# A change to a kernel

A Trainium2 kernel in Tile. Each change is traced through the code before it is run; then its result is given, and at the end why.

## The inputs

From the reference program:

~~~python
D_MODEL = 1024
BATCH = 1
SEQ = 2048
DEPTH = 1
DEC_BATCH = 8
DEC_SEQ = 16
PAST_LEN = 1024
CHUNK = 64
D_SSM = D_MODEL // 2
SSM_CH = 16
SSM_GROUPS = D_SSM // SSM_CH
SSM_STATE = 64
D_ATTN = D_MODEL - D_SSM
HEAD_DIM = 64
N_HEADS = D_ATTN // HEAD_DIM
PAST_CHUNKS = 8
BAND = PAST_CHUNKS + 1
REL_CLIP = 128
N_REL = 2 * REL_CLIP + 1
EPS = 1e-6
NEG_INF = -1e30
DT_MIN = 1e-3
DT_MAX = 1e-1
SPLITS = [D_SSM, 2 * D_SSM, 2 * D_SSM + D_ATTN, 2 * D_SSM + 2 * D_ATTN, 2 * D_SSM + 3 * D_ATTN]
D_IN = 2 * D_SSM + 4 * D_ATTN
kernel_name = "hymba_s5_chunkband_stream_step"
_drawn_inputs = setup_inputs
def setup_inputs(seed: int = 0) -> dict:
    key = jax.random.key(seed)
    ks = jax.random.split(key, 24)
    f32 = jnp.float32
    kv_rows = min(PAST_CHUNKS * CHUNK, PAST_LEN)
    nrm = lambda k, shp: jax.random.normal(k, shp, f32)
    a_im_base = math.pi * jnp.arange(SSM_STATE, dtype=f32)
    return {
        "x_prompt": nrm(ks[0], (BATCH, SEQ, D_MODEL)),
        "x_sample": nrm(ks[1], (DEC_BATCH, DEC_SEQ, D_MODEL)),
        "cache_k": nrm(ks[2], (DEPTH, DEC_BATCH, kv_rows, N_HEADS, HEAD_DIM)),
        "cache_v": nrm(ks[3], (DEPTH, DEC_BATCH, kv_rows, N_HEADS, HEAD_DIM)),
        "state_ssm_re": 0.1 * nrm(ks[4], (DEPTH, DEC_BATCH, SSM_GROUPS, SSM_STATE)),
        "state_ssm_im": 0.1 * nrm(ks[5], (DEPTH, DEC_BATCH, SSM_GROUPS, SSM_STATE)),
        "norm_gain": 1.0 + 0.05 * nrm(ks[6], (DEPTH, D_MODEL)),
        "w_in": nrm(ks[7], (DEPTH, D_MODEL, D_IN)) * D_MODEL ** -0.5,
        "ssm_a_re": -0.5 + 0.01 * nrm(ks[8], (DEPTH, SSM_GROUPS, SSM_STATE)),
        "ssm_a_im": a_im_base + 0.01 * nrm(ks[9], (DEPTH, SSM_GROUPS, SSM_STATE)),
        "ssm_b_re": nrm(ks[10], (DEPTH, SSM_GROUPS, SSM_STATE, SSM_CH)) * (2 * SSM_CH) ** -0.5,
        "ssm_b_im": nrm(ks[11], (DEPTH, SSM_GROUPS, SSM_STATE, SSM_CH)) * (2 * SSM_CH) ** -0.5,
        "ssm_c_re": nrm(ks[12], (DEPTH, SSM_GROUPS, SSM_CH, SSM_STATE)) * SSM_STATE ** -0.5,
        "ssm_c_im": nrm(ks[13], (DEPTH, SSM_GROUPS, SSM_CH, SSM_STATE)) * SSM_STATE ** -0.5,
        "ssm_d": nrm(ks[14], (DEPTH, SSM_GROUPS, SSM_CH)),
        "ssm_log_dt": jax.random.uniform(ks[15], (DEPTH, SSM_GROUPS), f32, math.log(DT_MIN), math.log(DT_MAX)),
        "w_glu": nrm(ks[16], (DEPTH, D_SSM, 2 * D_SSM)) * D_SSM ** -0.5,
        "q_norm_gain": 1.0 + 0.05 * nrm(ks[17], (DEPTH, HEAD_DIM)),
        "k_norm_gain": 1.0 + 0.05 * nrm(ks[18], (DEPTH, HEAD_DIM)),
        "rel_bias": 0.1 * nrm(ks[19], (DEPTH, N_HEADS, N_REL)),
        "w_out": nrm(ks[20], (DEPTH, D_MODEL, D_MODEL)) * D_MODEL ** -0.5,
    }
def setup_inputs(seed=0):
    import zlib
    import numpy as np
    out = dict(_drawn_inputs(seed))
    spreads = {}
    factors = {'ssm_a_re': 3.896,
     'ssm_c_re': 4.059,
     'ssm_c_im': 3.899,
     'q_norm_gain': 8.0,
     'rel_bias': 8.0}
    for name, (base, spread) in spreads.items():
        noise = np.random.default_rng([zlib.crc32(name.encode()), seed]).standard_normal(out[name].shape)
        drawn = base * np.exp(spread * noise) if base else spread * noise
        out[name] = __import__('jax').numpy.asarray(drawn.astype(out[name].dtype))
    for name, factor in factors.items():
        out[name] = (out[name] * factor).astype(out[name].dtype)
    return out
~~~

## The kernel

This version passes the check below. Parts that the changes do not touch are left out, as marked.

~~~python
import math
from contextlib import ExitStack
import concourse.bass as bass
import concourse.tile as tile
from concourse import mybir
F32 = mybir.dt.float32
F32R = mybir.dt.float32r
I32 = mybir.dt.int32
AF = mybir.ActivationFunctionType
OP = mybir.AluOpType
AX = mybir.AxisListType
PSUM = bass.MemoryType.PSUM
DRAM = bass.MemoryType.DRAM
NT = 17
TILES = [16] + list(range(16))
NG, CH, NS = 32, 16, 64
# ... lines 17 to 20 left out
NH, HD = 8, 64
EPS = 1e-6
GB = 4
# ... lines 24 to 26 left out
def fv(ap):
    return ap.bitcast(F32)
def ap_of(t, offset, pat):
    return bass.AP(tensor=t.tensor, offset=t.offset + offset, ap=pat)
class Build:
    def __init__(self, tc, I, O):
        self.tc, self.nc, self.I, self.O = tc, tc.nc, I, O
        self.flags = {}
        self.stacks = []
    def pool(self, st, name, bufs=1, side="left", space=None):
# ... lines 37 to 41 left out
        return st.enter_context(self.tc.tile_pool(**kw))
    def consts(self, st):
        nc, I = self.nc, self.I
# ... lines 45 to 48 left out
        self.u_d = d.tile([NT * 128, 512], F32, name="u_d")
# ... lines 50 to 52 left out
        self.vp_d = d.tile([2048, NH, 2, 64], F32, name="vp_d")
        self.vs_d = d.tile([128, 512], F32, name="vs_d")
        self.ga_d = d.tile([NT * 128, 512], F32, name="ga_d")
        self.gs_d = d.tile([NT * 128, 512], F32, name="gs_d")
        self.mt_d = d.tile([NT, 128, 8, 128], F32, name="mt_d")
# ... lines 58 to 64 left out
        self.nhalf = c.tile([128, 8], F32, name="nhalf")
        nc.vector.memset(self.nhalf, -0.5)
# ... lines 67 to 70 left out
        self.kgrow = c.tile([128, 64], F32, name="kgrow")
# ... lines 72 to 74 left out
        self.ksd = d.tile([128, 4, 128], F32, name="ksd")
        self.qsd = d.tile([128, 4, 128], F32, name="qsd")
    def late_consts(self):
        nc, I = self.nc, self.I
# ... lines 79 to 82 left out
        nc.sync.dma_start(self.kgrow, ap_of(I["k_norm_gain"], 0, [[0, 128], [1, 64]]))
        self.bias_line()
    PASSES = [("u", "k"), ("v", "q"), ("ga", "gs")]
    NAMES = ["u", "gs", "q", "k", "v", "ga"]
    NR = 5
    def open_fg(self, st):
        self.wp = self.pool(st, "w")
        self.hp = self.pool(st, "h", bufs=2)
        self.ev = self.pool(st, "ev", bufs=2)
        I = self.I
        self.chunks = []
        for ps in range(3):
            for gi in range(2):
                c = 512 * self.NAMES.index(self.PASSES[ps][gi])
                self.chunks += [((ps, gi, k), I["w_in"][128 * k:128 * k + 128, c:c + 512], k) for k in range(8)]
        for f in (1, 0):
            self.chunks += [((3, f, k), I["w_glu"][128 * k:128 * k + 128, 512 * f:512 * f + 512], None) for k in range(4)]
        for f in (0, 1):
            self.chunks += [((4, f, k), I["w_out"][128 * k:128 * k + 128, 512 * f:512 * f + 512], None) for k in range(8)]
        self.raws = {}
        self.W = {}
        self.step = 0
# ... lines 105 to 110 stand in the diff
            self.nc.sync.dma_start(raw, self.chunks[n][1])
            self.raws[n] = raw
    def conv_w(self):
        nc = self.nc
        n = self.nconv
        self.nconv += 1
        key, _, k = self.chunks[n]
        raw = self.raws.pop(n)
        hi = self.wp.tile([128, 512], F32R, tag="whi", name="whi", bufs=16)
        lo = self.wp.tile([128, 512], F32R, tag="wlo", name="wlo", bufs=16)
        if k is None:
            nc.scalar.activation(out=hi, in_=raw, func=AF.Copy)
            nc.vector.tensor_sub(lo, raw, fv(hi))
        else:
            gcol = self.gain[:, k:k + 1]
            nc.scalar.activation(out=hi, in_=raw, func=AF.Copy, scale=gcol)
            nc.vector.scalar_tensor_tensor(lo, raw, gcol, fv(hi), op0=OP.mult, op1=OP.subtract)
        self.W[key] = (hi, lo)
        self.load_w(n + self.NR)
    def due(self, start, gap, n):
        self.cq += [start + gap * j for j in range(n)]
    def tick(self):
        self.step += 1
# ... lines 134 to 144 stand in the diff
        mm(z, a, whi, start=first, stop=False)
        mm(z, a, wlo, start=False, stop=False)
        mm(z, b, whi, start=False, stop=last)
    def inproj(self):
        nc, I, tc = self.nc, self.I, self.tc
        wp, hp, ev = self.wp, self.hp, self.ev
# ... lines 151 to 157 stand in the diff
            if i >= len(seq):
                return
            ps, t = seq[i]
            raw = hp.tile([128, 8, 128], F32, tag="xraw", name="xraw", bufs=1)
            w = 8 // parts
            for j in range(parts):
                nc.sync.dma_start(raw[:, w * j:w * j + w], I["xT"][t][:, w * j:w * j + w])
# ... lines 165 to 169 left out
            if ps == 0:
                xt = xp.tile([128, 1024], F32, tag="xtok", name="xtok")
                nc.sync.dma_start(xt, x3[t])
            XR[i] = raw, xt
        def sumsq(i):
            t = seq[i][1]
            xt = XR.pop(i)[1]
            if xt is not None:
                nc.scalar.activation(out=xt, in_=xt, func=AF.Square, accum_out=self.ss[:, t:t + 1])
                r = self.rstd[:, t:t + 1]
                nc.gpsimd.tensor_scalar(r, self.ss[:, t:t + 1], 1.0 / 1024, EPS, op0=OP.mult, op1=OP.add)
                nc.gpsimd.tensor_tensor(out=r, in0=r, in1=self.nhalf[:, 0:1], op=OP.pow)
                nc.gpsimd.tensor_scalar(self.hrstd[:, t:t + 1], r, 0.5, None, op0=OP.mult)
            dma_h(i + 1)
        def split_h(i, parts=1):
            raw = XR[i][0]
            hi = hp.tile([128, 8, 128], F32R, tag="hhi", name="hhi")
            lo = hp.tile([128, 8, 128], F32R, tag="hlo", name="hlo")
            w = 8 // parts
            for j in range(parts):
                c = slice(w * j, w * j + w)
                nc.scalar.activation(out=hi[:, c], in_=raw[:, c], func=AF.Copy)
                nc.vector.tensor_sub(lo[:, c], raw[:, c], fv(hi[:, c]))
                if parts > 1:
# ... lines 194 to 246 stand in the diff
                gcol = (self.kg2 if g == "k" else self.qg2)[:, 0:1]
# ... lines 248 to 263 stand in the diff
            o = ev.tile([128, 512], F32, tag="plain", name="plain")
# ... lines 265 to 272 stand in the diff
        while self.nconv < 16:
            self.conv_w()
            if self.nconv == 8:
                sumsq(0)
            if self.nconv == 10:
                self.late_consts()
        for ps in range(3):
            for ti, t in enumerate(TILES):
                last = ti == NT - 1
                if last:
                    self.due(self.step + 4, 1.25, 16 if ps < 2 else 8)
                for gi in range(2):
                    g = passes[ps][gi]
                    z = self.psm.tile([128, 512], F32, tag="mm", name="z")
                    for k in range(8):
                        self.busy = bool(self.cq)
                        self.mm3(z, hs[0][:, k], hs[1][:, k], W[ps, gi, k], k == 0, k == 7)
                        if gi == 0 and k == 1:
                            if ps == 2 and last:
                                while not self.flags.get("y"):
                                    yield 500
                                self.glu_load(0)
                            else:
                                nxt = conv_h(ps * NT + ti + 1)
                        self.tick()
                        if ps == 2 and last and gi == 1 and k == 3:
                            self.glu_tr(0)
# ... lines 300 to 311 stand in the diff
        k = pool.tile([128, w], F32, tag="ek", name="ek")
        r = pool.tile([128, w], F32, tag="er", name="er")
        p = pool.tile([128, w], F32, tag="ep", name="ep")
        ki = pool.tile([128, w], I32, tag="eki", name="eki")
        l2e = 1.4426950408889634
# ... lines 317 to 319 left out
        ts(k, k, MAGIC, None, op0=OP.subtract)
# ... lines 321 to 329 left out
        stt(out, p, 1.0, fv(ki), op0=OP.add, op1=OP.mult)
    def s5(self):
        nc, I, tc = self.nc, self.I, self.tc
# ... lines 333 to 336 left out
        ps = self.pool(st, "s5ps", side="right", space=PSUM)
# ... lines 338 to 344 left out
        X = cp.tile([128, NG, CH], F32, name="X")
        Xs = cp.tile([128, NG, CH], F32, name="Xs")
        PB = cp.tile([128, 1280], F32, name="PB")
        C1 = PB[:, 0:512].rearrange("p (g h) -> p g h", g=NG)
        C2 = PB[:, 512:1024].rearrange("p (g h) -> p g h", g=NG)
        h0 = PB[:, 1024:1280].rearrange("p (g b) -> p g b", g=NG)
        ArD = cp.tile([128, NG, 9], F32, name="ArD")
        AiD = cp.tile([128, NG, 9], F32, name="AiD")
        ArS = cp.tile([128, NG, 9], F32, name="ArS")
        AiS = cp.tile([128, NG, 9], F32, name="AiS")
        cb = cp.tile([128, NG, 32], F32, name="cb")
        sb = cp.tile([128, NG, 32], F32, name="sb")
        AH0 = cp.tile([128, NG, NB], F32, name="AH0")
        AH0s = cp.tile([128, NG, NB], F32, name="AH0s")
        rho = cp.tile([128, NG], F32, name="rho")
        FINp = cp.tile([128, NG], F32, name="FINp")
# ... lines 361 to 379 left out
        are, aim, ldt = PA[:, 0:32], PA[:, 32:64], PA[:, 64:96]
# ... lines 381 to 387 left out
        tt(lr, dt, are, op=OP.mult)
# ... lines 389 to 401 left out
        ll, a, ra, e, th, tl = tiny("ll"), tiny("a"), tiny("ra"), tiny("e"), tiny("th"), tiny("tl")
# ... lines 403 to 410 left out
        tt(th, a, e, op=OP.add)
        ts(th, th, MAGIC12, MAGIC12, op0=OP.add, op1=OP.subtract)
        tt(tl, a, th, op=OP.subtract)
# ... lines 414 to 417 left out
        for lo, n, base, step in ((0, 9, 0, 1), (9, 16, 8, 8), (25, 16, 0, 128)):
# ... lines 419 to 463 left out
        ts(nr, ArD[:, :, 1], 1.0, None, op0=OP.subtract)
        tt(den, are, are, op=OP.mult)
# ... lines 466 to 469 left out
        tt(fr, nr, are, op=OP.mult)
# ... lines 471 to 473 left out
        tt(fi, A1i, are, op=OP.mult)
        tt(t0, nr, aim, op=OP.mult)
        tt(fi, fi, t0, op=OP.subtract)
# ... lines 477 to 479 left out
        shc = [128, NG, CH]
        T1 = pp.tile(shc, F32, name="T1")
        frb = fr[:, :, None].to_broadcast(shc)
        fib = fi[:, :, None].to_broadcast(shc)
        tt(X, B1, frb, op=OP.mult)
        tt(T1, B2, fib, op=OP.mult)
        tt(X, X, T1, op=OP.add)
# ... lines 487 to 489 left out
        tt(Xs, Xs, T1, op=OP.subtract)
        yield 500
        shb = [128, NG, NB]
        T2 = pp.tile(shb, F32, name="T2")
        a8 = ArD[:, :, 8:9].to_broadcast(shb)
        i8 = AiS[:, :, 8:9].to_broadcast(shb)
# ... lines 496 to 500 left out
        tt(AH0s, AH0s, T2, op=OP.subtract)
        yield 500
        pst.close()
        while not self.flags.get("u"):
            yield None
        mp = self.pool(st, "s5m", side="right", bufs=2)
        Tm = []
        for i in range(2):
            t = cp2 = mp.tile([128, GB, 128], F32, name=f"T{i}", bufs=1)
# ... lines 510 to 516 stand in the diff
            sha = [128, GB, 9, CH]
            ca = mp.tile(sha, F32, tag="CA", name="CA", bufs=3)
            tmp = mp.tile(sha, F32, tag="btmp", name="btmp", bufs=1)
            tt(ca, C1[:, gs, None, :].to_broadcast(sha), ArS[:, gs, :, None].to_broadcast(sha), op=OP.mult)
            tt(tmp, C2[:, gs, None, :].to_broadcast(sha), AiD[:, gs, :, None].to_broadcast(sha), op=OP.mult)
            tt(ca, ca, tmp, op=OP.subtract)
            CA[b] = ca
            shv = [128, GB, 8, CH]
            vb = mp.tile(shv, F32, tag="bt", name="VBp", bufs=1)
            tmp2 = mp.tile(sha, F32, tag="btmp", name="btmp", bufs=1)
            t2 = tmp2[:, :, 0:8]
            tt(vb, X[:, gs, None, :].to_broadcast(shv), ArD[:, gs, 7::-1, None].to_broadcast(shv), op=OP.mult)
            tt(t2, Xs[:, gs, None, :].to_broadcast(shv), AiS[:, gs, 7::-1, None].to_broadcast(shv), op=OP.mult)
            tt(vb, vb, t2, op=OP.add)
            VBp[b] = vb
        def build_b(b):
            gs = slice(b * GB, (b + 1) * GB)
            pv = ps.tile([128, GB, 128], F32, tag="ut", name="pv")
            for g in range(GB):
                nc.tensor.transpose(pv[:, g], VBp[b][:, g].rearrange("p j h -> p (j h)"), self.ident)
            vb = mp.tile([128, GB, 128], F32, tag="VB", name="VB")
            nc.scalar.activation(out=vb, in_=pv, func=AF.Copy)
            VB[b] = vb
        def build_c(b):
            pk = ps.tile([16, GB, 128], F32, tag="ut", name="pk")
# ... lines 542 to 552 stand in the diff
        U, P, UT, HP = {}, {}, {}, {}
        def load_u(b, i):
            c0, n = BLK[i]
            u = mp.tile([128, L, GB * CH], F32, tag="U", name="U", bufs=3)
            nc.sync.dma_start(u[0:n], u4[c0:c0 + n, :, b * GB * CH:(b + 1) * GB * CH])
            U[b, i] = u
        def perm_u(b, i):
            n = BLK[i][1]
            u = U.pop((b, i))
            o = mp.tile([128, GB, L, CH], F32, tag="P", name="P")
            src = u[0:n].rearrange("p j (g h) -> p g j h", g=GB)
            nc.scalar.activation(out=o[0:n], in_=src, func=AF.Copy)
            P[b, i] = o.rearrange("p g j h -> p g (j h)")
        def step_a(b, i):
            c0, n = BLK[i]
            if i == 0:
                UT[b] = mp.tile([128, GB, 272], F32, tag="UT", name="UT")
                HP[b] = mp.tile([128, GB, 273], F32, tag="HP", name="HP")
                nc.vector.memset(HP[b][:, :, 0:1], 0.0)
                nc.vector.tensor_copy(HP[b][:, :, 257:273].rearrange("p g (b k) -> p g b k", k=2)[:, :, :, 0],
                                      h0[:, b * GB:(b + 1) * GB, :])
            p = ps.tile([128, GB, 128], F32, tag="ut", name="ut")
            o = P.pop((b, i))
            for g in range(GB):
                nc.tensor.transpose(p[:, g, 0:n], o[0:n, g], self.ident[0:n, 0:n])
            nc.scalar.activation(out=UT[b][:, :, c0:c0 + n], in_=p[:, :, 0:n], func=AF.Copy)
        def feed(n):
            def blk(m):
                return m // 3, m % 3
            if n + 3 < 3 * NBATCH:
                load_u(*blk(n + 3))
            if n + 1 < 3 * NBATCH:
                perm_u(*blk(n + 1))
            if n < 3 * NBATCH:
                step_a(*blk(n))
        def tables(q):
            sh = [128, 16, 16]
            co = mp.tile(sh, F32, tag="cos", name="cos", bufs=4)
            si = mp.tile(sh, F32, tag="sin", name="sin", bufs=4)
            tmp = mp.tile(sh, F32, tag="ttmp", name="ttmp", bufs=1)
            def bb(x):
                return x[:, q, None, 0:16].to_broadcast(sh)
            def aa(x):
                return x[:, q, 16:32, None].to_broadcast(sh)
            gtt(out=co, in0=aa(cb), in1=bb(cb), op=OP.mult)
            gtt(out=tmp, in0=aa(sb), in1=bb(sb), op=OP.mult)
            gtt(out=co, in0=co, in1=tmp, op=OP.subtract)
            tmp = mp.tile(sh, F32, tag="ttmp", name="ttmp", bufs=1)
            gtt(out=si, in0=aa(sb), in1=bb(cb), op=OP.mult)
            gtt(out=tmp, in0=aa(cb), in1=bb(sb), op=OP.mult)
            gtt(out=si, in0=si, in1=tmp, op=OP.add)
            return co.rearrange("p a b -> p (a b)"), si.rearrange("p a b -> p (a b)")
        VV, TB, GG = {}, {}, {}
# ... lines 606 to 609 left out
        def step_swap(b, g):
            v = VV[b, g]
            vs = mp.tile([128, 272], F32, tag="vs", name="vs")
            nc.scalar.activation(out=vs[0:64], in_=v[64:128], func=AF.Copy)
            nc.scalar.activation(out=vs[64:128], in_=v[0:64], func=AF.Copy)
            VV[b, g] = v, vs
        def step_rot(b, g):
            q = b * GB + g
            v, vs = VV.pop((b, g))
            co, si = TB.pop(q)
            t1 = mp.tile([128, 256], F32, tag="t1", name="t1", bufs=1)
            t2 = mp.tile([128, 256], F32, tag="t2", name="t2", bufs=1)
            G = mp.tile([128, 256], F32, tag="G", name="G")
            tt(t1, co, v[:, 0:256], op=OP.mult)
            hp = HP[b][:, g, 257:273].rearrange("p (b k) -> p b k", k=2)
            v2 = v[:, 256:272].rearrange("p (b k) -> p b k", k=2)
            vs2 = vs[:, 256:272].rearrange("p (b k) -> p b k", k=2)
            x8 = mp.tile([128, NB], F32, tag="x8", name="x8")
            tt(t2, si, vs[:, 0:256], op=OP.mult)
            tt(hp[:, :, 1], v2[:, :, 0], AH0[:, q], op=OP.add)
            tt(t1, t1, t2, op=OP.add)
            stt(FINs[:, :, q], hp[:, :, 1], ArD[:, q, 8:9], v2[:, :, 1], op0=OP.mult, op1=OP.add)
            nc.vector.tensor_tensor_scan(G, rho[:, q:q + 1].to_broadcast([128, 256]), t1, 0.0, op0=OP.mult, op1=OP.add)
# ... lines 633 to 635 left out
        def step_gs(b, g):
            G, co, si = GG[b, g]
            Gs = mp.tile([128, 256], F32, tag="Gs", name="Gs", bufs=1)
            nc.scalar.activation(out=Gs[0:64], in_=G[64:128], func=AF.Copy)
            nc.scalar.activation(out=Gs[64:128], in_=G[0:64], func=AF.Copy)
            GG[b, g] = G, Gs, co, si
        def step_h(b, g):
            q = b * GB + g
            G, Gs, co, si = GG.pop((b, g))
            t3 = mp.tile([128, 256], F32, tag="t1", name="t1", bufs=1)
            t4 = mp.tile([128, 256], F32, tag="t2", name="t2", bufs=1)
            tt(t3, co, G, op=OP.mult)
            tt(t4, si, Gs, op=OP.mult)
            tt(HP[b][:, g, 1:257], t3, t4, op=OP.subtract)
            nc.vector.tensor_copy(FINp[:, q:q + 1], HP[b][:, g, 256:257])
        def step_c(b, i):
            c0, n = BLK[i]
            p = ps.tile([128, GB, 128], F32, tag="y", name="y", bufs=2)
            h0c = c0 if i < 2 else 257
            for g in range(GB):
                nc.tensor.matmul(p[0:n, g], UT[b][:, g, c0:c0 + n], Tm[b % 2][:, g], start=True, stop=False)
                nc.tensor.matmul(p[0:n, g], HP[b][:, g, h0c:h0c + n],
                                 CA[b][:, g, 1:9].rearrange("p j h -> p (j h)"), start=False, stop=True)
# ... lines 659 to 664 stand in the diff
            load_u(0, n)
        build_a(0)
        TB[0] = tables(0)
        TB[1] = tables(1)
        yield 4 * SL
        perm_u(0, 0)
# ... lines 671 to 681 stand in the diff
                if sl < 4:
                    step_b1(b, sl)
                    step_swap(b, sl)
                    q = b * GB + sl
                    if q + 2 < NG:
# ... lines 687 to 698 stand in the diff
                        build_b(b + 1)
                        yield SL
# ... lines 701 to 712 stand in the diff
        nc.vector.tensor_copy(of, pf)
        nc.scalar.dma_start(self.O["rp"], of[:, 0:64])
        nc.scalar.dma_start(self.O["ip"], of[:, 64:128])
        for i in range(2):
            pf = ps.tile([128, 128], F32, tag="ut", name="pf2")
            nc.tensor.transpose(pf, FINs[:, 4 * i:4 * i + 4].rearrange("p b g -> p (b g)"), self.ident)
            of = mp.tile([128, 128], F32, tag="bt", name="of2", bufs=1)
            nc.vector.tensor_copy(of, pf)
            nc.scalar.dma_start(self.O["rs"][128 * i:128 * i + 128], of[:, 0:64])
            nc.scalar.dma_start(self.O["is"][128 * i:128 * i + 128], of[:, 64:128])
        yield 300
        self.flags["y"] = True
        st.close()
    def bias_line(self):
        nc, I = self.nc, self.I
# ... lines 728 to 733 left out
        nc.vector.tensor_scalar(rl[:, 0:511], rr[:, 0:1].to_broadcast([NH, 511]), -1.0, None, op0=OP.mult)
# ... lines 735 to 739 left out
    def decode(self):
        nc, I = self.nc, self.I
        st = ExitStack()
        p = self.pool(st, "dec", side="right", bufs=2)
        ps = self.pool(st, "decps", side="right", space=PSUM)
# ... lines 745 to 747 left out
        nc.sync.dma_start(kts, self.ksd)
        qbd = p.tile([128, 4, NB, 32], F32, name="qbd", bufs=1)
        nc.gpsimd.memset(qbd, 0.0)
        for s in range(2):
            r = slice(64 * s, 64 * s + 64)
            nc.sync.dma_start(qbd[r, :, :, 16 * s:16 * s + 16].rearrange("p m b i -> p (m b) i"),
                              self.qsd[r].rearrange("p m (b i) -> p (m b) i", b=NB))
        m0 = p.tile([128, 1], F32, name="m0", bufs=1)
        m1 = p.tile([128, 1], F32, name="m1", bufs=1)
        nc.vector.tensor_reduce(m0, self.ident.rearrange("p (m s i) -> p s m i", m=4, s=2)[:, 0], axis=AX.XY, op=OP.add)
        nc.vector.tensor_scalar(m1, m0, -1.0, 1.0, op0=OP.mult, op1=OP.add)
        KV, SM, PT = {}, {}, {}
# ... lines 760 to 769 stand in the diff
            r0 = 2048 + 16 * b
            nc.sync.dma_start(vn, self.vs_d[16 * b:16 * b + 16, :])
            nc.sync.dma_start(ga, ap_of(self.ga_d, r0 * 512, [[64, NH], [512, 16], [1, 64]]))
            KV[b] = vc, vn, ga
        def qk(b):
            kc = KC.pop(b)
            s = ps.tile([128, 2, 512], F32, tag="s", name="s")
            for m in range(4):
# ... lines 778 to 780 left out
                nc.tensor.matmul(o[:, 0, 0:264], q, kc[:, m, 0:264], start=True, stop=True, tile_position=tp)
                nc.tensor.matmul(o[:, 1, 0:248], q, kc[:, m, 264:512], start=True, stop=True, tile_position=tp)
# ... lines 783 to 786 left out
            nc.vector.tensor_tensor_reduce(out=sn.rearrange("p (a k) -> p a k", a=2), in0=s[:, :, 0:264],
                                           in1=Dn.rearrange("p (a k) -> p a k", a=2), scale=1.0, scalar=3e38,
                                           op0=OP.add, op1=OP.min, accum_out=mn[:, 0:1])
            SM[b] = sn, mn
        def soft(b):
            sn, mn = SM[b]
            pr = p.tile([128, 528], F32, tag="pr", name="pr")
            nc.scalar.activation(out=pr, in_=sn, func=AF.Exp, scale=-1.0, bias=mn[:, 0:1], accum_out=mn[:, 1:2])
# ... lines 795 to 798 left out
        def tr(b):
            pr, mn = SM[b]
            t = ps.tile([128, 8, 128], F32, tag="pt", name="pt")
# ... lines 802 to 805 left out
            nc.scalar.activation(out=o[:, 0:4], in_=t[:, 0:4], func=AF.Copy)
            nc.vector.tensor_copy(o[0:16, 4], t[0:16, 4])
            PT[b] = o
        def pv(b):
            vc, vn, ga = KV.pop(b)
            t = PT.pop(b)
            pr, mn = SM.pop(b)
            o = ps.tile([128, 128], F32, tag="o", name="o")
# ... lines 814 to 846 left out
        t = ps.tile([128, 8, 128], F32, tag="pt", name="pt")
# ... lines 848 to 854 left out
    def attention(self):
        nc, I = self.nc, self.I
        st = ExitStack()
        p = self.pool(st, "att", side="right", bufs=2)
        ps = self.pool(st, "attps", side="right", space=PSUM)
        NP = 8
        sub = nc.gpsimd.tensor_tensor
        KS, Q, VB, BI, GA = {}, {}, {}, {}, {}
        S, PR, PT, SUM, OT, GT = {}, {}, {}, {}, {}, {}
# ... lines 864 to 869 left out
        for m, P in units:
# ... lines 871 to 881 left out
        def load(n):
            m, g, B, u = jobs[n]
            cols = slice(256 * B, 256 * B + 256)
            def rows(src, x):
                return src[x, 128 * m:128 * m + 128, cols].rearrange("(s d) t -> d s t", s=2)
            if (g, m) not in KS:
                KS[g, m] = p.tile([128, 2, width], F32R, tag="ks", name="ks")
# ... lines 889 to 901 left out
        def load_ga(u):
            m, P = u
            ga = p.tile([128, 2, 128], F32, tag="ga", name="ga", bufs=3)
            nc.sync.dma_start(ga, self.ga_d[256 * P:256 * P + 256, 128 * m:128 * m + 128]
                              .rearrange("(t p) e -> p t e", p=128))
            GA[u] = ga
        def span(i):
            return max(0, i - 4), i + 1
        def qk(x):
            m, P, s, a = x
            i = 2 * P + a
# ... lines 913 to 915 left out
            ps_s = ps.tile([128, 2, 512], F32, tag="s", name="s")
            ks = KS[grp[P], m][:, s]
            key = 128 * k0 - 256 * base[grp[P]]
            for bank, (c0, w) in enumerate(parts):
                for j, qq in enumerate(Q[m, P]):
                    nc.tensor.matmul(ps_s[:, bank, 0:w], qq[:, s, 128 * a:128 * a + 128],
                                     ks[:, key + c0:key + c0 + w], start=(j == 0), stop=(j == 1))
# ... lines 923 to 930 left out
            nc.vector.tensor_tensor_reduce(out=o, in0=i0, in1=i1, scale=1.0, scalar=3e38, op0=OP.add, op1=OP.min,
                                           accum_out=mn)
            S[x] = sn, mn, n
        def soft(x):
            m, P, s, a = x
            sn, mn, n = S.pop(x)
            if (m, P) not in SUM:
                SUM[m, P] = p.tile([128, 2, 2], F32, tag="sum", name="sum", bufs=3)
            nc.scalar.activation(out=sn[:, 0:n], in_=sn[:, 0:n], func=AF.Exp, scale=-1.0, bias=mn,
                                 accum_out=SUM[m, P][:, a, s:s + 1])
            PR[x] = sn
        def tr(x):
            m, P, s, a = x
            k0, k1 = span(2 * P + a)
            pr = PR.pop(x)
            t = ps.tile([128, 8, 128], F32, tag="pt", name="pt")
            for k in range(k1 - k0):
                nc.tensor.transpose(t[:, k], pr[:, 128 * k:128 * k + 128], self.ident)
            if a == 0:
                PT[m, P, s] = (p.tile([128, 6, 2, 128], F32R, tag="pth", name="pth"),
                               p.tile([128, 6, 2, 128], F32R, tag="ptl", name="ptl"))
            j = k0 - (2 * P - 4)
# ... lines 953 to 959 stand in the diff
            w0 = 2 * P - 4
            kts = [2 * P] + [k for k in range(max(0, w0), 2 * P + 2) if k != 2 * P]
            hl = PT.pop(x)
            for n, k in enumerate(kts):
                a0, a1 = (0, 1) if k == w0 else ((1, 2) if k == 2 * P + 1 else (0, 2))
                w = VB[grp[P], m, k // 2][:, k % 2, s, :]
                for j, t in enumerate(hl):
                    nc.tensor.matmul(o[:, a0:a1], w, t[:, k - w0, a0:a1, :], start=(n == 0 and j == 0),
                                     stop=(n == len(kts) - 1 and j == 1), skip_group_check=True)
            if s == 0:
                OT[m, P] = p.tile([128, 2, 128], F32, tag="ot", name="ot")
# ... lines 971 to 977 stand in the diff
            nc.vector.reciprocal(out=sm, in_=sm)
            g4 = g.rearrange("p t (s d) -> p t s d", s=2)
            nc.gpsimd.tensor_tensor(out=g4, in0=g4, in1=sm[:, :, :, None].to_broadcast([128, 2, 2, 64]), op=OP.mult)
            GT[u] = g
        def gate_b(u):
            m, P = u
            g = GT.pop(u)
            t = self.pst.tile([128, 2, 128], F32, tag="tr", name="tg")
            for a in range(2):
# ... lines 987 to 998 stand in the diff
            nj += 1
        load_ga(units[0])
        yield 5 * SL
        N = len(subs)
        for i in range(N + 8):
            if i < N:
                x = subs[i]
                ui = i // 4
                m, P = units[ui]
                while not self.flags.get(("ga", 2 * P + 1)):
# ... lines 1009 to 1029 stand in the diff
                if lastu and r in (0, 2) and nb < len(heads):
                    bias(heads[nb])
                    nb += 1
                if r == 1 and ui + 1 < len(units):
                    load_ga(units[ui + 1])
                if ui + 1 < len(units):
                    while nj < need[ui + 1] and need[ui + 1] - nj > 1 - r:
                        load(nj)
                        nj += 1
        self.flags["att"] = True
        st.close()
    def glu_load(self, t):
        if t >= NT:
            return
        y = self.ev.tile([128, 512], F32, tag="zs", name="y")
        self.nc.sync.dma_start(y, self.y_d[128 * t:128 * t + 128])
        self.GY[t] = y
    def glu_tr(self, t):
        nc = self.nc
        y = self.GY.pop(t)
        pt = self.pst.tile([128, 4, 128], F32, tag="tr", name="ty")
        for k in range(4):
            nc.tensor.transpose(pt[:, k], y[:, 128 * k:128 * k + 128], self.ident)
        hi = self.hp.tile([128, 8, 128], F32R, tag="hhi", name="yh")
        lo = self.hp.tile([128, 8, 128], F32R, tag="hlo", name="yl")
        nc.scalar.activation(out=hi[:, 0:4], in_=pt, func=AF.Copy)
        nc.vector.tensor_tensor(out=lo[:, 0:4], in0=pt, in1=fv(hi[:, 0:4]), op=OP.subtract)
        self.GY[t] = hi, lo
    GY = {}
    def glu(self):
        nc = self.nc
        W, Z = self.W, {}
        def out(t):
            ms = Z.pop(t)
            pt = self.pst.tile([128, 4, 128], F32, tag="tr", name="tm")
            for k in range(4):
                nc.tensor.transpose(pt[:, k], ms[:, 128 * k:128 * k + 128], self.ident)
            o = self.ev.tile([128, 4, 128], F32, tag="kt", name="mo", bufs=1)
            nc.scalar.activation(out=o, in_=pt, func=AF.Copy)
            nc.scalar.dma_start(self.mt_d[t, :, 0:4, :], o)
        for t in range(NT):
            if t == 0:
                self.due(self.step + 16, 10, 8)
            if t == NT - 1:
                self.due(self.step + 2, 1.25, 8)
            hi, lo = self.GY.pop(t)
            g = self.ev.tile([128, 512], F32, tag="plain", name="gs")
            nc.sync.dma_start(g, self.gs_d[128 * t:128 * t + 128])
            z = {}
            for f in (1, 0):
# ... lines 1080 to 1092 left out
                if f == 1:
                    th = self.ev.tile([128, 512], F32, tag="sq", name="th", bufs=1)
# ... lines 1095 to 1102 left out
    def outproj(self):
        nc, I, O = self.nc, self.I, self.O
        x3 = I["x"].rearrange("(t p) d -> t p d", p=128)
        M, H = {}, {}
# ... lines 1107 to 1112 left out
        def conv(i):
            m = M.pop(i)
            hi = self.hp.tile([128, 8, 128], F32R, tag="hhi", name="mh")
            lo = self.hp.tile([128, 8, 128], F32R, tag="hlo", name="ml")
# ... lines 1117 to 1125 left out
        for i, t in enumerate(TILES):
# ... lines 1127 to 1133 left out
            hi, lo = H.pop(i)
            for f in range(2):
# ... lines 1136 to 1146 left out
                o = self.ev.tile([128, 512], F32, tag="plain", name="o")
                nc.vector.tensor_tensor(out=o, in0=z, in1=x, op=OP.add)
                dst = O["yp"][128 * t:128 * t + 128, c] if t < 16 else O["ys"][:, c]
# ... lines 1150 to 1197 left out
def layout(inp):
# ... lines 1199 to 1201 left out
    def rows(v):
        return v.reshape(64, -1)
    def dup(top, bot):
        return np.concatenate([top, bot], axis=0)
    are, aim = g["ssm_a_re"][0].T, g["ssm_a_im"][0].T
# ... lines 1207 to 1234 left out
def kernel(**inputs):
# ... lines 1236 to 1239 left out
    arrays, I, O = {}, {}, {}
    for name, a in lay.items():
        arrays[f"in_{name}_dram"] = a
        I[name] = nc.dram_tensor(f"in_{name}_dram", a.shape, mybir.dt.from_np(a.dtype), kind="ExternalInput").ap()
    for i, (name, shape) in enumerate(OUTS.items()):
        O[name] = nc.dram_tensor(f"out_{i}_dram", shape, F32, kind="ExternalOutput").ap()
# ... lines 1246 to 1249 left out
~~~

## The check

Each version is built for the chip and then run in the instruction-level simulator with its race detector on. The run must end, and the outputs must be finite and agree with the reference within bounds. A version can fail by a data race, a semaphore race, a deadlock, NaN or inf, wrong values, a read of memory that it has not written, or a refusal by the build. The simulator fills memory that was never written with NaN and refuses most reads of bytes that still belong to an earlier tile. Tile gives a tile its slot at its first write; tiles of one tag take their slots in the order in which the code first writes them, while other ready work may be reordered; a deadlock over slots is found when the kernel is built. The race detector takes semaphore waits and drains, with what follows from them, as order. Queue order serves between TensorE's matmuls and transposes, except in the row-tile case below; on another engine it does not order a compute instruction's write after an earlier compute instruction's read, whatever the distance. It also counts as data races, when nothing orders them, two engines on one PSUM bank and 32-partition quadrant, reads included; two matmuls from different row tiles of one tiling mode into one bank and quadrant; and two Pool instructions in which different Q7 cores both read or both write the same 16 partitions, the cores being counted from each operand's start partition. A wait on an engine's compute instruction covers its earlier compute instructions. Most reads of SBUF or PSUM bytes last written under another tensor's name are refused, padding included.

## Change 1, to the kernel above

~~~diff
--- before.py
+++ after.py
@@ -105,6 +105,7 @@
         self.cq = []
         self.nconv = 0
         self.later = []
+        self.nd = 0
     def load_w(self, n):
         if n < len(self.chunks):
             raw = self.wp.tile([128, 512], F32, tag="wraw", name="wraw", bufs=self.NR)
@@ -134,11 +135,12 @@
         while self.cq and self.step >= self.cq[0]:
             self.cq.pop(0)
             self.conv_w()
-        if self.step % 2 == 0:
-            for e in self.later:
-                e[0] -= 1
-            while self.later and self.later[0][0] <= 0:
-                self.later.pop(0)[1]()
+        while self.later and self.later[0][0] <= self.step:
+            self.later.pop(0)[2]()
+    def defer(self, n, fn):
+        self.nd += 1
+        self.later.append((self.step + n, self.nd, fn))
+        self.later.sort(key=lambda e: e[:2])
     def mm3(self, z, a, b, w, first, last):
         whi, wlo = w
         mm = self.nc.tensor.matmul
@@ -151,7 +153,7 @@
         xst = ExitStack()
         xp = self.pool(xst, "xt")
         x3 = I["x"].rearrange("(t p) d -> t p d", p=128)
-        passes, W, later = self.PASSES, self.W, self.later
+        passes, W = self.PASSES, self.W
         seq = [(ps, t) for ps in range(3) for t in TILES]
         XR = {}
         def dma_h(i, parts=1):
@@ -194,53 +196,61 @@
                     self.conv_w()
             return hi, lo
         def conv_h(i):
-            hs = split_h(i)
-            sumsq(i)
-            return hs
+            raw = XR[i][0]
+            hi = hp.tile([128, 8, 128], F32R, tag="hhi", name="hhi")
+            lo = hp.tile([128, 8, 128], F32R, tag="hlo", name="hlo")
+            nc.scalar.activation(out=hi, in_=raw, func=AF.Copy)
+            def rest():
+                nc.vector.tensor_sub(lo, raw, fv(hi))
+                sumsq(i)
+            self.defer(2, rest)
+            return hi, lo
         def rows(t):
             return slice(t * 128, (t + 1) * 128)
+        def store(n, dst, src):
+            self.defer(n, lambda: nc.scalar.dma_start(dst, src))
         def ev_plain(g, t, z):
             r = self.rstd[:, t:t + 1]
             if g == "v" and t < 16:
                 w = ev.tile([128, NH, 2, 64], F32R, tag="vhl", name="vhl", bufs=1)
                 z3 = z.rearrange("p (h d) -> p h d", h=NH)
                 nc.scalar.activation(out=w[:, :, 0], in_=z3, func=AF.Copy, scale=r)
-                nc.vector.scalar_tensor_tensor(w[:, :, 1], z3, r, fv(w[:, :, 0]), op0=OP.mult, op1=OP.subtract)
-                nc.scalar.dma_start(self.vp_d[rows(t)], fv(w))
+                self.defer(1, lambda: nc.vector.scalar_tensor_tensor(w[:, :, 1], z3, r, fv(w[:, :, 0]), op0=OP.mult,
+                                                                     op1=OP.subtract))
+                store(4, self.vp_d[rows(t)], fv(w))
                 if t < 12:
                     return
             o = ev.tile([128, 512], F32, tag="plain", name="plain")
             if g == "u":
                 nc.scalar.activation(out=o, in_=z, func=AF.Copy, scale=r)
-                nc.scalar.dma_start(self.u_d[rows(t)], o)
+                store(1, self.u_d[rows(t)], o)
             else:
                 nc.vector.tensor_scalar(o, z, r, None, op0=OP.mult)
                 if t < 16:
-                    nc.scalar.dma_start(self.O["vp"][(t - 12) * 128:(t - 11) * 128], o)
+                    store(4, self.O["vp"][(t - 12) * 128:(t - 11) * 128], o)
                 else:
-                    nc.scalar.dma_start(self.vs_d, o)
-                    nc.scalar.dma_start(self.O["vs"], o)
+                    store(3, self.vs_d, o)
+                    store(3, self.O["vs"], o)
         def ev_norm(g, t, z):
             r = self.rstd[:, t:t + 1]
             zs = ev.tile([128, 512], F32, tag="zs", name="zs")
             sq = ev.tile([128, 512], F32, tag="sq", name="sq", bufs=1)
             s8 = ev.tile([128, 8], F32, tag="s8", name="s8")
+            nc.scalar.activation(out=sq, in_=z, func=AF.Square, scale=r)
             nc.scalar.activation(out=zs, in_=z, func=AF.Copy, scale=r)
-            nc.scalar.activation(out=sq, in_=z, func=AF.Square, scale=r)
-            nc.vector.tensor_reduce(s8, sq.rearrange("p (h d) -> p h d", h=8), axis=AX.X, op=OP.add)
-            nc.gpsimd.tensor_scalar(s8, s8, 1.0 / 64, EPS, op0=OP.mult, op1=OP.add)
-            nc.gpsimd.tensor_tensor(out=s8, in0=s8, in1=self.nhalf, op=OP.pow)
             z3 = zs.rearrange("p (h d) -> p h d", h=8)
-            nc.vector.tensor_mul(z3, z3, s8[:, :, None].to_broadcast([128, 8, 64]))
-            if g == "k" and t >= 12:
-                o = ev.tile([128, 512], F32, tag="plain", name="plain")
-                nc.gpsimd.tensor_tensor(out=o.rearrange("p (h d) -> p h d", h=8), in0=z3,
-                                        in1=self.kgrow[:, None, :].to_broadcast([128, 8, 64]), op=OP.mult)
-                if t < 16:
-                    nc.scalar.dma_start(self.O["kp"][(t - 12) * 128:(t - 11) * 128], o)
-                else:
-                    nc.scalar.dma_start(self.O["ks"], o)
-            def fin():
+            def power():
+                nc.vector.tensor_reduce(s8, sq.rearrange("p (h d) -> p h d", h=8), axis=AX.X, op=OP.add)
+                nc.gpsimd.tensor_scalar(s8, s8, 1.0 / 64, EPS, op0=OP.mult, op1=OP.add)
+                nc.gpsimd.tensor_tensor(out=s8, in0=s8, in1=self.nhalf, op=OP.pow)
+            def scale():
+                nc.vector.tensor_mul(z3, z3, s8[:, :, None].to_broadcast([128, 8, 64]))
+                if g == "k" and t >= 12:
+                    o = ev.tile([128, 512], F32, tag="plain", name="plain")
+                    nc.gpsimd.tensor_tensor(out=o.rearrange("p (h d) -> p h d", h=8), in0=z3,
+                                            in1=self.kgrow[:, None, :].to_broadcast([128, 8, 64]), op=OP.mult)
+                    store(4, self.O["kp"][(t - 12) * 128:(t - 11) * 128] if t < 16 else self.O["ks"], o)
+            def turn():
                 pt = self.pst.tile([128, 4, 128], F32, tag="tr", name="pt")
                 for m in range(4):
                     nc.tensor.transpose(pt[:, m], zs[:, m * 128:(m + 1) * 128], self.ident)
@@ -248,16 +258,19 @@
                 if t == 16:
                     o = ev.tile([128, 4, 128], F32, tag="kt", name="kt", bufs=1)
                     nc.scalar.activation(out=o, in_=pt, func=AF.Copy, scale=gcol)
-                    nc.scalar.dma_start(self.ksd if g == "k" else self.qsd, o)
+                    store(2, self.ksd if g == "k" else self.qsd, o)
                     return
                 hi = ev.tile([128, 4, 128], F32R, tag="kt", name="kth", bufs=1)
                 lo = ev.tile([128, 4, 128], F32R, tag="ktl", name="ktl", bufs=1)
                 nc.scalar.activation(out=hi, in_=pt, func=AF.Copy, scale=gcol)
-                nc.vector.scalar_tensor_tensor(lo, pt, gcol, fv(hi), op0=OP.mult, op1=OP.subtract)
+                self.defer(2, lambda: nc.vector.scalar_tensor_tensor(lo, pt, gcol, fv(hi), op0=OP.mult,
+                                                                     op1=OP.subtract))
                 for x, o in enumerate((hi, lo)):
                     dst = (self.kt_d if g == "k" else self.qt_d)[x].rearrange("(m p) t -> p m t", p=128)
-                    nc.scalar.dma_start(dst[:, :, t * 128:(t + 1) * 128], fv(o))
-            later.append([7, fin])
+                    store(2 + 3 * x, dst[:, :, t * 128:(t + 1) * 128], fv(o))
+            self.defer(2, power)
+            self.defer(7, scale)
+            self.defer(11, turn)
         def ev_silu(g, t, z):
             th = ev.tile([128, 512], F32, tag="zs", name="th")
             xs = ev.tile([128, 512], F32, tag="sq", name="xs", bufs=1)
@@ -265,8 +278,11 @@
             h = self.hrstd[:, t:t + 1]
             nc.scalar.activation(out=th, in_=z, func=AF.Tanh, scale=h)
             nc.vector.tensor_scalar(xs, z, h, None, op0=OP.mult)
-            nc.vector.scalar_tensor_tensor(o, th, 1.0, xs, op0=OP.add, op1=OP.mult)
-            nc.scalar.dma_start((self.ga_d if g == "ga" else self.gs_d)[rows(t)], o)
+            self.defer(1, lambda: nc.vector.scalar_tensor_tensor(o, th, 1.0, xs, op0=OP.add, op1=OP.mult))
+            def put():
+                nc.scalar.dma_start((self.ga_d if g == "ga" else self.gs_d)[rows(t)], o)
+                self.flags[g, t] = True
+            self.defer(4, put)
         EV = {"u": ev_plain, "v": ev_plain, "k": ev_norm, "q": ev_norm, "ga": ev_silu, "gs": ev_silu}
         dma_h(0, 4)
         hs = split_h(0, 4)
@@ -300,12 +316,11 @@
                             self.glu_load(1)
                         yield 650
                     EV[g](g, t, z)
-                    self.flags[g, t] = True
                 hs = nxt
             if ps == 0:
                 xst.close()
-            for g in passes[ps]:
-                self.flags[g] = True
+            if ps == 0:
+                self.defer(2, lambda: self.flags.update(u=True))
     def exp_dve(self, pool, out, x, w):
         nc = self.nc
         ts, stt = nc.vector.tensor_scalar, nc.vector.scalar_tensor_tensor
@@ -510,7 +525,7 @@
             nc.gpsimd.memset(t, 0.0)
             Tm.append(t)
         gtt = nc.gpsimd.tensor_tensor
-        CA, VB, VBp = {}, {}, {}
+        CA, VB, VBp, KR, YS = {}, {}, {}, {}, {}
         NBATCH = NG // GB
         def build_a(b):
             gs = slice(b * GB, (b + 1) * GB)
@@ -542,11 +557,16 @@
             for g in range(GB):
                 nc.tensor.matmul(pk[:, g], X[:, b * GB + g, :], CA[b][:, g, 0:8].rearrange("p j h -> p (j h)"),
                                  start=True, stop=True)
-            kr = mp.tile([16, GB, 128], F32, tag="bt", name="kr", bufs=1)
+            KR[b] = pk
+        def build_d(b):
+            pk = KR[b]
+            kr = KR[b] = mp.tile([16, GB, 128], F32, tag="bt", name="kr", bufs=1)
             nc.vector.tensor_copy(kr, pk)
             nc.vector.tensor_tensor(out=kr[:, :, 0:16], in0=kr[:, :, 0:16], in1=Deye[:, b * GB:(b + 1) * GB], op=OP.add)
+        def build_e(b):
+            kr = KR.pop(b)
             for j in range(8):
-                nc.gpsimd.dma_start(Tm[b % 2][16 * j:16 * j + 16, :, 16 * j:128], kr[:, :, 0:128 - 16 * j])
+                nc.scalar.dma_start(Tm[b % 2][16 * j:16 * j + 16, :, 16 * j:128], kr[:, :, 0:128 - 16 * j])
         u4 = self.u_d.rearrange("(c j) e -> c j e", j=L)
         y4 = self.y_d.rearrange("(c j) e -> c j e", j=L)
         BLK = [(0, 128), (128, 128), (256, 16)]
@@ -659,6 +679,10 @@
             y = mp.tile([128, L, GB * CH], F32, tag="y", name="y")
             nc.scalar.activation(out=y[0:n].rearrange("p j (g h) -> p g j h", g=GB),
                                  in_=p[0:n].rearrange("p g (j h) -> p g j h", j=L), func=AF.Gelu_apprx_tanh)
+            YS[b, i] = y
+        def step_y(b, i):
+            c0, n = BLK[i]
+            y = YS.pop((b, i))
             nc.scalar.dma_start(y4[c0:c0 + n, :, b * GB * CH:(b + 1) * GB * CH], y[0:n])
         SL = self.SL_S5
         for n in range(3):
@@ -671,11 +695,16 @@
         build_b(0)
         yield SL
         for n in range(3):
+            if n == 1:
+                build_d(0)
             feed(n)
-            if n == 1:
+            if n == 0:
                 build_c(0)
+            if n == 2:
+                build_e(0)
             yield SL
         for b in range(NBATCH):
+            nx = b + 1 < NBATCH
             for sl in range(6):
                 if 2 <= sl:
                     step_gs(b, sl - 2)
@@ -687,12 +716,14 @@
                         TB[q + 2] = tables(q + 2)
                 if 1 <= sl < 5:
                     step_rot(b, sl - 1)
+                if b and 1 <= sl < 4:
+                    step_y(b - 1, sl - 1)
+                yield SL
                 if 2 <= sl:
                     step_h(b, sl - 2)
-                yield SL
                 if b and sl < 3:
                     step_c(b - 1, sl)
-                if b + 1 < NBATCH:
+                if nx:
                     if sl == 0:
                         build_a(b + 1)
                     if sl == 3:
@@ -701,12 +732,16 @@
                     if sl == 4:
                         build_c(b + 1)
                         yield SL
+                        build_d(b + 1)
                     if sl >= 3:
                         feed(3 * (b + 1) + sl - 3)
+                    if sl == 5:
+                        build_e(b + 1)
                 yield SL
         for i in range(3):
             step_c(NBATCH - 1, i)
             yield 1740
+            step_y(NBATCH - 1, i)
         pf = ps.tile([32, 128], F32, tag="ut", name="pf")
         nc.tensor.transpose(pf, FINp, self.ident)
         of = mp.tile([32, 128], F32, tag="bt", name="of", bufs=1)
@@ -760,10 +795,10 @@
         KC = {}
         def load_k(b):
             if b < NB:
-                KC[b] = p.tile([128, 4, 512], F32, tag="kc", name="kc")
+                KC[b] = p.tile([128, 4, 512], F32, tag="kc", name="kc", bufs=3)
                 nc.sync.dma_start(KC[b], I["kcT"][b])
         def load_v(b):
-            vc = p.tile([128, 4, 512], F32, tag="vc", name="vc")
+            vc = p.tile([128, 4, 512], F32, tag="vc", name="vc", bufs=3)
             vn = p.tile([16, 512], F32, tag="vn", name="vn")
             ga = p.tile([128, 64], F32, tag="ga", name="ga")
             nc.sync.dma_start(vc, I["vc"][b].rearrange("(t p) e -> p t e", p=128))
@@ -953,7 +988,7 @@
             n = k1 - k0
             h, l = (v[:, j:j + n, a, :] for v in PT[m, P, s])
             nc.scalar.activation(out=h, in_=t[:, 0:n], func=AF.Copy)
-            nc.vector.tensor_tensor(out=l, in0=t[:, 0:n], in1=fv(h), op=OP.subtract)
+            post.append(lambda: nc.vector.tensor_tensor(out=l, in0=t[:, 0:n], in1=fv(h), op=OP.subtract))
         def pv(x):
             m, P, s = x
             o = ps.tile([128, 2, 128], F32, tag="o", name="o")
@@ -971,7 +1006,8 @@
             mine, other = ((slice(0, 64), slice(64, 128)), (slice(64, 128), slice(0, 64)))[s]
             tmp = p.tile([128, 2, 128], F32, tag="tmp", name="tmp", bufs=1)
             nc.scalar.activation(out=tmp[mine], in_=o[other], func=AF.Copy)
-            nc.vector.tensor_tensor(out=OT[m, P][mine], in0=o[mine], in1=tmp[mine], op=OP.add)
+            ot = OT[m, P]
+            post.append(lambda: nc.vector.tensor_tensor(out=ot[mine], in0=o[mine], in1=tmp[mine], op=OP.add))
         def gate_a(u):
             sm = SUM.pop(u)
             g = GA.pop(u)
@@ -987,12 +1023,20 @@
                 nc.tensor.transpose(t[:, a], g[:, a], self.ident)
             o = p.tile([128, 2, 128], F32, tag="mo", name="mo")
             nc.vector.tensor_mul(o, OT.pop(u), t)
-            nc.scalar.dma_start(self.mt_d[2 * P:2 * P + 2, :, 4 + m, :].rearrange("t p q -> p t q"), o)
+            def put():
+                nc.scalar.dma_start(self.mt_d[2 * P:2 * P + 2, :, 4 + m, :].rearrange("t p q -> p t q"), o)
+                if m == 3:
+                    self.flags["att", P] = True
+            post.append(put)
         subs = [(m, P, s, a) for m, P in units for s in range(2) for a in range(2)]
         SL = self.SL_ATT
         heads = [2 * m + s for g in range(len(starts)) for m in range(4) for s in range(2)]
         bias(heads[0])
         bias(heads[1])
+        post = []
+        def flush():
+            while post:
+                post.pop(0)()
         nb, nj = 2, 0
         while nj < need[0]:
             load(nj)
@@ -1009,21 +1053,23 @@
                     yield None
                 qk(x)
                 yield SL
+                flush()
                 soft(x)
             if 0 <= i - 1 < N:
                 tr(subs[i - 1])
                 yield SL
+                flush()
             if i >= 2 and i - 2 < N and subs[i - 2][3] == 1:
                 pv(subs[i - 2][:3])
                 yield SL
+                flush()
             if i >= 4 and (i - 4) % 4 == 0 and (i - 4) // 4 < len(units):
                 gate_a(units[(i - 4) // 4])
             if i >= 7 and (i - 7) % 4 == 0 and (i - 7) // 4 < len(units):
                 u = units[(i - 7) // 4]
                 gate_b(u)
-                if u[0] == 3:
-                    self.flags["att", u[1]] = True
                 yield SL // 2
+                flush()
             if i < N:
                 r = i % 4
                 lastu = P == starts[grp[P]] + self.GROUPS[grp[P]] - 1
~~~

### Trace

1. Hunks in diff order.
- `open_fg`: counter `nd`.
- `tick`/`defer`: the queue is keyed by due step and fires on every tick.
- `conv_h`: `lo` and `sumsq(i)` deferred 2 ticks; tags hhi, hlo, xraw, xtok.
- `ev_plain`, `ev_norm`, `ev_silu`: second instructions and stores deferred; tags vhl, plain, zs, sq, s8, kt, ktl, PSUM mm, tr.
- Flags: `(g,t)` set only in `put`; `u` set 2 ticks after pass 0; the other whole-pass flags removed.
- s5: `build_c` split into c/d/e, Tm DMAs move to the ACT queue; `step_y` split off; `step_h` moved; PSUM tag `ut`, SBUF tags `bt`, `y`.
- decode: `kc`, `vc` get 3 slots.
- attention: two VectorE instructions and the `mt_d` store go through `post`.

2. Clock. One tick follows each `mm3`, 8 per group, 16 per tile. With a tile starting at step S, EV of gi=0 runs at S+8 and EV of gi=1 at S+16.

3. `conv_h`. It is called at k=1 with step S+1, so `rest` fires at S+3. The next tile reads `lo` from S+16. `xraw` (bufs=1): `rest` reads `raw`, then `sumsq` calls `dma_h(i + 1)`, so the next write follows the last read in program order. `rstd[:, t]` is written at S+3 of the previous tile, 21 ticks before its first EV. `xst.close()` after pass 0: the last xtok use is `sumsq(16)` in tile index 15, well before. Closed.

4. Pass 0 (u, k). The u store fires at S+9. For k, with E=S+16: `power` E+2, `scale` E+7, `turn` E+11, the kp/ks store E+11, hi store E+13, `lo` E+13, lo store E+16. `sq` (bufs=1) is read at E+2 and rewritten at E+16. `kt` is rewritten at E+27, after its store at E+13. `plain` (2 slots): k's `o` is written at E+7, u's at E+8, freed at E+11 and E+9; the next writes come at E+23 and E+24. At E+13 the `lo` defer has the lower `nd`, and the lo store is three ticks later, so `lo` is written before it is stored.

5. Flag `u`. The last u store fires at S+9; the flag rises at S+18, so every `u_d` write precedes `load_u`.

6. Boundary 0→1 (t=15 k, then t=16 v). k's `o` is written at E+7 and stored at E+11. v's `o` is written at E+8 into the other slot, free since S+11. Two live tiles, two slots.

7. Pass 1 (v, q). v at S+8 writes `w[:, :, 0]`, the low half at S+9, the store at S+12. `z` of v is now read at S+9, while q's `z` is first written just after S+8. Without a stall of the PE this needs two `mm` slots; the `psm` pool line is left out. For t=12 to 15 the `o` read of `z` is on VectorE after a ScalarE read of the same bank; Tile's tracker serialises same-bank pairs of two engines within one tensor. `vhl` (bufs=1) is rewritten 16 ticks later, after its store.

8. Boundary 1→2: is there a slot cycle on `zs`? q t=15 holds `zs` slot A from E to `turn` at E+11. ga `th` is written at E+8 (slot B), read at E+9. gs `th` at E+16 finds A free. `sq`: read E+2, `xs` written E+8, read E+9, rewritten E+16. The qt stores end at E+16. Attention starts a unit on `("ga", 2 * P + 1)`; for P=0 that is t=1, the third tile of pass 2, rising at E+44. So qt, kt and vp stores are all issued by then. Likely closed; the `flags.get` loop itself holds back only a unit's `qk`, not its loads.

9. End of pass 2, last tile t=15. `glu_load(0)` writes `y` under tag zs at S+1, read by `glu_tr(0)` at S+12. ga `th` S+8..S+9 takes the second slot. `glu_load(1)` comes right after `glu_tr(0)` in gi=1; gs `th` at S+16 then has the other slot. The gs `put` for t=15 fires at S+20, needing ticks in `glu`; `self.due(self.step + 16, …)` there shows the clock still runs. `glu` reads `gs_d` row block 15 only at t=15. `plain`: gs `o` is written at S+17, and `glu`'s `g` is written in program order at S+16. `g` takes a slot freed at S+12 or earlier, `o` the other, freed at S+20. The rest of `glu` (1080–1102) is left out.

10. Removed flags. Whole-pass flags for k, v, q, ga, gs and tile flags for u, k, v, q are no longer set. The printed readers use `u`, `y` and `("ga", n)`. The driver (1150–1197) that starts decode is left out; s5 ending with `y` is waited on only in the last tile of pass 2.

11. s5 prologue on tag `ut`. Order: `build_b(0)` pv; `feed(0)` p; `build_c(0)` pk; yield; `build_d(0)` reads pk; `feed(1)` p. No `ut` tile is written between pk's write and its read, so one slot suffices. `bt` (bufs=1): VBp(0) is released by the transposes of `build_b(0)`, `kr` is written in `build_d`, read by `build_e(0)` at n=2, and the next `bt` write is `build_a(1)` at sl=0.

12. s5 loop. sl=3: `build_b`, feed. sl=4: `build_c`, yield, `build_d`, feed. sl=5: feed, `build_e`. `build_a(b+2)` follows in the next batch, after the eight DMAs. `Tm[(b+1)%2]` was last read by `step_c(b-1, 2)` at sl=2, before the sl=5 write, and is next read by `step_c(b+1, ·)` two batches on. The DMA is fp32 to fp32, SBUF to SBUF, no cast, so it is legal on the ACT queue; the eight destinations are disjoint partition ranges.

13. `step_y`. `step_c(b-1, sl)` for sl=0,1,2 pairs with `step_y(b-1, sl-1)` at sl=1,2,3; at most one `y` is pending with two slots. The tail stores each block before the next.

14. `step_h` after the yield. Order within a slot stays gs, rot, h. `t1`/`t2` are consumed inside `step_rot` before `step_h` rewrites them. `step_c(b-1, 0)` needs the last `step_h(b-1, 3)`, issued at sl=5 of the previous batch.

15. Decode. Two extra 8 KiB slots per partition, 16 KiB. The pool total cannot be formed from the printed lines; the s5 pool it would follow on the right side holds far more tags.

16. Attention `post`. `tr` is followed by yield and flush, so `l` is written before `pv`, and `t` (tag pt) is read before the next `tr`. `pv` flushes before `gate_a`; `OT[m, P]` second half is added at i=4u+5 and popped at i=4u+7. `gate_b` borrows `pst` tag tr and reads it at once. `post` is bound before the loop, and the closures capture per-call locals. Every append has its flush in the same branch. During the foreground's yields attention's `gate_b` may write a `tr` tile between `turn` and its deferred `lo`, two ticks; the release sits after the waiting `tensor_mul` on VectorE if `pst` has one slot. In pass 1 attention is not running, and s5 uses its own pool, so no such write falls in that window.

17. Weighing. No printed line gives a certain fault. The riskiest new access is the deferred read of `z` in `ev_plain` at S+9, after the next `mm` tile is first written; with one slot it would deadlock on the PE only if the reader waited on PE work, and it waits only on the earlier ScalarE copy, so it closes either way. Remaining risks: removed flags read in the driver, decode space, slot order in `glu`. The forecast is a pass.

Verdict before the run: it passes the check (chance of passing: 66 in 100).

### Result

The version deadlocked.

~~~text
DeadlockException: Deadlock detected!
Tile cos_4673 (needed by I-4676, InstTensorTensor from kernel.py::617) is waiting for a slot of tag 'cos' (without tag= or offset=, a tile's tag is its name) of pool 's5m' (bufs=4); all of that tag's slots are held by cos_4214, cos_4456, cos_4525, cos_4589.
Tile wraw_4765 (needed by I-4766, InstDMACopy from kernel.py::112) is waiting for a slot of tag 'wraw' (without tag= or offset=, a tile's tag is its name) of pool 'w' (bufs=5); all of that tag's slots are held by wraw_1984, wraw_1993, wraw_4734, wraw_4746, wraw_4755.
If the tiles on a line above must be live at the same time, raise bufs= for their tag or give some of them another tag.
  line 1292, in kernel: with tile.TileContext(nc) as tc, tc.manual_schedule():
~~~

## Trying a fix

The first line names a fifth `cos` tile with all 4 slots held. At loop slot `sl`, `tables(q + 2)` is written while tables q-2 to q+1 live; q-2 is released by `step_h(b, sl - 2)`. The change put `yield SL` between these. The id gaps fit `sl` = 3. During the yield, `power` puts its `pow` on Pool behind the blocked table, then `scale` waits on VectorE for `s8`, ahead of `step_h`: a cycle. The `wraw` line is likely its consequence: with the burst at S+4, S+6, S+7, S+8, `scale` at S+7 holds up the fourth conversion's VectorE read, so 1984 stays held. Step 14 checked `t1` and `t2` only. Each table must follow the `step_h` that frees its slot; moving it needs no SBUF, unlike five slots, and mends `sin` too.

~~~diff
--- before.py
+++ after.py
@@ -712,7 +712,4 @@
                     step_b1(b, sl)
                     step_swap(b, sl)
-                    q = b * GB + sl
-                    if q + 2 < NG:
-                        TB[q + 2] = tables(q + 2)
                 if 1 <= sl < 5:
                     step_rot(b, sl - 1)
@@ -722,4 +719,7 @@
                 if 2 <= sl:
                     step_h(b, sl - 2)
+                q = b * GB + sl + 2
+                if sl < 4 and q < NG:
+                    TB[q] = tables(q)
                 if b and sl < 3:
                     step_c(b - 1, sl)
~~~

After `step_h(b, sl - 2)` at most three older tables live, so the new one fits in 4 slots and Pool waits only on VectorE work already issued. Each table is still made before its `step_rot`, three loop slots later within a batch and four across a batch edge at `sl` 2 and 3. No space is added in this pool. The main risk is a second fault hidden behind this build stop: the removed flags, decode's 16 KiB, or slots in left-out lines. Chance of passing: 77 in 100.

The patched version passed the check.

The run confirms that the cycle is gone; the patched version was not run on a chip. The patch cures the fault for the check. It gives up the earlier issue of each table, before the yield; `bufs=5` on `cos` and `sin` is another place, untested. Across a batch edge the lead is five loop slots, not four. Step 14 did not check "`t1` and `t2` only": it also covered `step_c`.

## Why change 1 failed

The rule is one of order: with each engine's order fixed by `tc.manual_schedule()`, a new tile may wait for a reader written later, provided neither that reader nor anything ahead of it in its queue waits on the blocked write or on work behind it in the stalled engine's queue, directly or through another engine. The Trainium skill page "PSUM — Partial Sum Buffer" states that VectorE and GpSimd queues are strict FIFO. The earlier kernel had the same overlap, but its printed calls between `tables` and `step_h` were only `step_rot`, on tables already built.

On a chip. The build stops while the instructions are being ordered, so no program exists and nothing reaches a chip.

The trace in hindsight. Step 14 went wrong in what it left out. "Order within a slot stays gs, rot, h" omits `tables(q + 2)`, and an unchanged order inside s5 does not make the moved `yield SL` harmless. Step 1 listed no `cos` or `sin` tag for the moved `step_h`, though that call is their last reader.

The printed code sufficed to raise the suspicion. `TB[0]` and `TB[1]` come from the prologue, sl=0 and sl=1 add two more, and sl=2 writes a fifth before the first `step_h`, against `bufs=4`. The yield falls inside that wait, and `power` and `scale` show foreground VectorE work that depends on Pool. For the tile named in the message, the gaps between the ids fit `tables(q + 2)` at sl=3, which waits for `step_h(b, 1)`. The driver that chooses what runs in the gap is left out; the ids of the `wraw` tiles, which follow the blocked `cos` tile, show that the foreground ran there.

Step 17 therefore named the wrong riskiest place. Its argument that one `mm` slot "closes either way" is also unsound: it looks only at what the reader waits on and not at what stands ahead of the reader in the VectorE queue, which is the same omission. Its remaining risks (removed flags, decode space, slot order in `glu`) all stand unchanged in the patched version, so none was a fault for the check.

To carry over. When a change puts other work ahead of a tile's last reader, as a moved `yield` in interleaved generators does, count the live tiles of every tag it reads against `bufs`. If a new tile is written before the reader that frees its slot, check whether the reader, or anything ahead of it in its queue, can wait on the stalled engine, directly or through another engine.
